# A change to a kernel

A Trainium2 kernel in raw Bass. Each change is traced through the code before it is run; then its result is given, and at the end why.

## The inputs

From the reference program:

~~~python
D_MODEL = 1024
BATCH = 1
SEQ = 256
DEPTH = 2
N_HEADS = 16
HEAD_DIM = D_MODEL // N_HEADS
ROPE_DIM = HEAD_DIM // 4
ROPE_THETA = 500000.0
NSA_KV_HEADS = 4
NSA_GROUP = N_HEADS // NSA_KV_HEADS
CMP_BLOCK = 32
CMP_STRIDE = 16
CMP_HIDDEN = 256
SEL_BLOCK = 64
SEL_TOPK = 16
WINDOW = 512
NSA_Q_CHUNK = 128
NSA_Q_DIM = N_HEADS * HEAD_DIM
NSA_KV_DIM = NSA_KV_HEADS * HEAD_DIM
NSA_IN = NSA_Q_DIM + 6 * NSA_KV_DIM + 3 * N_HEADS
MOBA_BLOCK = 256
MOBA_TOPK = 3
MOBA_Q_CHUNK = 64
D_FF = -(-8 * D_MODEL // (3 * 256)) * 256
ALPHA = (2 * DEPTH) ** 0.25
BETA = (8 * DEPTH) ** -0.25
N_NSA = (DEPTH + 1) // 2
N_MOBA = DEPTH // 2
LN_EPS = 1e-5
LARGE = 1e30
kernel_name = 'hybrid_nsa_moba_deepnorm'
~~~

The reference program's inputs, by name, type and shape:

~~~text
x: float32 [1, 256, 1024]
positions: int32 [1, 256]
nsa_w_in: float32 [1, 1024, 2608]
nsa_w_o: float32 [1, 1024, 1024]
nsa_ck_pos: float32 [1, 32, 64]
nsa_ck_w1: float32 [1, 2048, 256]
nsa_ck_w2: float32 [1, 256, 64]
nsa_cv_pos: float32 [1, 32, 64]
nsa_cv_w1: float32 [1, 2048, 256]
nsa_cv_w2: float32 [1, 256, 64]
moba_w_in: float32 [1, 1024, 3072]
moba_w_o: float32 [1, 1024, 1024]
ffn_wg: float32 [2, 1024, 2816]
ffn_wu: float32 [2, 1024, 2816]
ffn_wd: float32 [2, 2816, 1024]
ln1_g: float32 [2, 1024]
ln1_b: float32 [2, 1024]
ln2_g: float32 [2, 1024]
ln2_b: float32 [2, 1024]
~~~

## The kernel

This version passes the check below. Parts that the changes do not touch are left out, as marked.

~~~python
import math
from contextlib import ExitStack
import numpy as np
import concourse.bass as bass
from concourse import mybir
S = 256
D = 1024
HD = 64
NH = 16
KV = 4
HALF = 2
P = 128
KT = D // P
FF = 2816
FC = 256
NFC = FF // FC
CB = 32
CS = 16
NCMP = (S - CB) // CS + 1
HID = 256
ROPE = HD // 4
THETA = 500000.0
ALPHA = (2 * 2) ** 0.25
EPS = 1e-5
SCALE = HD ** -0.5
NEG = -1e30
UNIT = 2048
SLOTS = 3
NSA_CHUNKS = 5
MOBA_CHUNKS = 6
U_NSA = 0
U_WO0 = U_NSA + 2 * NSA_CHUNKS
U_FF0 = U_WO0 + 4
U_MOBA = U_FF0 + 3 * NFC
U_WO1 = U_MOBA + 2 * MOBA_CHUNKS
U_FF1 = U_WO1 + 4
UNITS = U_FF1 + 3 * NFC
NSA_JOBS = 16
MOBA_JOBS = 8
JOBS = NSA_JOBS + MOBA_JOBS
def build(nc, x_rows, x_cols, stream, w_gates, w1, w2, cpos, positions, norms, out):
# ... lines 42 to 45 left out
    ALU = mybir.AluOpType
    ACT = mybir.ActivationFunctionType
    AX = mybir.AxisListType
    with ExitStack() as ctx:
        def sb(name, shape, dt=f32):
            return ctx.enter_context(nc.sbuf_tensor(name, shape, dt))
        def sem(name):
            return ctx.enter_context(nc.semaphore(name))
        raw = sb("raw", [P, SLOTS, UNIT])
        w_hi = sb("w_hi", [P, SLOTS, UNIT], f32r)
        w_lo = sb("w_lo", [P, SLOTS, UNIT], f32r)
        x = sb("x", [P, HALF, D])
        a_hi = sb("a_hi", [P, HALF, KT, P], f32r)
# ... lines 59 to 61 left out
        rows = sb("rows", [P, 2, HALF, 512])
        twice = sb("twice", [P, HALF, 8, 2, HD])
        arena = sb("arena", [P, 8192])
        values = arena[:, 0:3072].rearrange("p (h n) -> p h n", h=HALF)
        probs = arena[:, 3072:4608].rearrange("p (b n) -> p b n", b=2)
        probsT = arena[:, 4608:6144].rearrange("p (b n) -> p b n", b=2)
        silu = arena[:, 6144:6656].rearrange("p (h n) -> p h n", h=HALF)
        h_rows = arena[:, 6656:7168].rearrange("p (h n) -> p h n", h=HALF)
        hid_rep = arena[:, 6656:7168].rearrange("p (m b n) -> p m b n", m=2, b=2)
        e_cmp = arena[:, 7168:7680].rearrange("p (h n c) -> p h n c", h=HALF, c=16)
        e_cmpT = arena[:, 7680:8192].rearrange("p (b h r) -> p b h r", b=2, h=HALF)
        w1_sb = arena[:, :].rearrange("p (a j n) -> p a j n", a=2, n=HID)
        gain = sb("gain", [P, 2, D])
        h_hi = sb("h_hi", [P, HALF, 2, P], f32r)
        h_lo = sb("h_lo", [P, HALF, 2, P], f32r)
        blocks = sb("blocks", [P, 2, CS, KV, NCMP])
        hidT = sb("hidT", [P, 2, 2, KV, 16])
        w2k_sb = sb("w2k_sb", [P, 2, 2, HD])
        w2v_sb = sb("w2v_sb", [P, 2, HD])
        wg_raw = sb("wg_raw", [P, KT, 48])
        wg_hi = sb("wg_hi", [P, KT, 48], f32r)
        wg_lo = sb("wg_lo", [P, KT, 48], f32r)
        cpos_sb = sb("cpos_sb", [P, 2, CS])
        kcz = sb("kcz", [P, KV, 2, 16])
        vcz = sb("vcz", [P, 2, 8, HD])
        cmp_stat = sb("cmp_stat", [P, 4, HALF * NH])
        gates = sb("gates", [P, HALF, NH, 3])
        neg_max = sb("neg_max", [P, JOBS, HALF, 2])
        sums = sb("sums", [P, JOBS, HALF, 2])
        coef = sb("coef", [P, JOBS, HALF, 2])
        pos_i = sb("pos_i", [P, HALF], i32)
        pos_f = sb("pos_f", [P, HALF])
        inv = sb("inv", [P, 16])
        phase = sb("phase", [P, 2, 16])
        ang = sb("ang", [P, 3, HALF, 16])
        cos2 = sb("cos2", [P, HALF, 16])
        sin2 = sb("sin2", [P, HALF, 16])
        turn = sb("turn", [P, 2, HALF, 8, 16])
# ... lines 100 to 110 left out
        ps = ctx.enter_context(nc.psum_tensor("ps", [P, 8, 512], f32))
        raw_in = [sem(f"raw_in{s}") for s in range(SLOTS)]
        hi_ready = sem("hi_ready")
        lo_ready = sem("lo_ready")
        w_used = sem("w_used")
        xT_in = [sem(f"xT_in{h}") for h in range(HALF)]
        x_in = sem("x_in")
# ... lines 118 to 122 left out
        a_lo_ready = sem("a_lo_ready")
# ... lines 124 to 148 left out
        max_ready = sem("max_ready")
        p_ready = sem("p_ready")
        p_scaled = sem("p_scaled")
        pT_done = sem("pT_done")
        pT_ready_a = sem("pT_ready_a")
        pT_ready_v = sem("pT_ready_v")
        pv_done = sem("pv_done")
        silu_ready = sem("silu_ready")
        h_ready = sem("h_ready")
        hT_done = sem("hT_done")
        h_hi_ready = sem("h_hi_ready")
        h_lo_ready = sem("h_lo_ready")
        half_sums = sem("half_sums")
        var_ready = sem("var_ready")
        rstd_ready = sem("rstd_ready")
        x_ready = sem("x_ready")
        xT_done = sem("xT_done")
        v_step = sem("v_step")
        g_step = sem("g_step")
        stored = sem("stored")
        block = ctx.enter_context(nc.Block())
        SMALL = 6
        A_X, A_O0, A_N0, A_N1, A_O1 = 2, 10, 14, 18, 26
        KC, VC, Q0, Q1, KS, KW, MQ0, MQ1, MK0, MK1 = range(10)
        def nsa_job(i):
            t, branch = i // 2, i % 2
            s = branch * KV + t // 2
            return t, s, (128 * s + 64, 128 * s), branch == 0, branch == 1
        def moba_job(i):
            return i, i, (192 * i, 192 * i + 64), True, True
        NSA = dict(jobs=NSA_JOBS, job=nsa_job, j0=0, a0=A_X)
        MOBA = dict(jobs=MOBA_JOBS, job=moba_job, j0=NSA_JOBS, a0=A_N1)
        MOBA_BANKS = [0, 2, 0, 2, 6, 6]
        SUM_BANK = [0, 4, 0, 4]
        acc_flat = ps[:, :, :].rearrange("p b n -> p (b n)")
        x_cols_raw = twice[:, :, :, :, :].rearrange("p h g t d -> p h (g t d)")
        set_ps = ps[:, 4:6, :].rearrange("p b (t r) -> p (b t) r", r=S)
        hT_ps = ps[:, 2, :].rearrange("p (h t r) -> p h t r", h=HALF, t=2)
        def out_ps(t):
            return ps[:, 6 + t % 2, 0:S].rearrange("p (h r) -> p h r", h=HALF)
        win_ps = ps[:, 2:4, :].rearrange("p b (t r) -> p (b t) r", r=S)
        def set_target(k, lo, hi):
            if k in (Q0, Q1, MQ0, MQ1):
                i = k % 2 if k >= MQ0 else k - Q0
                return qT[lo:hi, 4 * i:4 * i + 4, :]
            i = (k - KS) if k < MQ0 else k - MK0
            return kz[lo:hi, 4 * i:4 * i + 4, lo // HD, :]
        @block.sync
        def _(sp):
# ... lines 198 to 202 left out
            with sp.Fori(1, UNITS // SLOTS) as t:
                for s in range(SLOTS):
                    sp.wait_ge(lo_ready, (t - 1) * SLOTS + s + 1)
                    unit = stream[bass.ds(t * SLOTS + s, 1), :, :].rearrange("a p n -> (a p) n")
                    sp.dma_start(raw[:, s, :], unit).then_inc(raw_in[s], 16)
            for part in range(4):
                sp.wait_ge(x_ready, 12 + part + 1)
# ... lines 210 to 215 left out
            def link(ins):
                steps[0] += 1
                ins.then_inc(g_step, 1)
                gp.wait_ge(g_step, steps[0])
# ... lines 220 to 249 left out
            def load_gain(l):
                gp.dma_start(gain[:, 0, :], norms[l, 0:1, :].to_broadcast([P, D])).then_inc(gain_in, 16)
                gp.dma_start(gain[:, 1, :], norms[l, 1:2, :].to_broadcast([P, D])).then_inc(gain_in, 16)
            def roots(l):
                for half in range(HALF):
                    gp.wait_ge(var_ready, 2 * l + half + 1)
                    link(nc.gpsimd.tensor_scalar(var_eps[:, l, half:half + 1], mean_var[:, l, half, 1:2],
                                                 1.0, EPS, ALU.mult, ALU.add))
                    nc.gpsimd.tensor_tensor(rstd[:, l, half:half + 1], var_eps[:, l, half:half + 1],
                                            minus_half[:, :], ALU.pow).then_inc(rstd_ready, 1)
                if l < 3:
                    gp.wait_ge(x_ready, 4 * (l + 1))
                    load_gain(l + 1)
# ... lines 263 to 272 left out
        def _(act):
# ... lines 274 to 279 left out
            units = [0]
            def copy(dst, src, scale=1.0):
                return nc.scalar.activation(dst, src, ACT.Copy, scale=scale)
            def round_unit(s, arrived, used):
                act.wait_ge(raw_in[s], arrived)
                if used is not None:
                    act.wait_ge(w_used, used)
                copy(w_hi[:, s, :], raw[:, s, :]).then_inc(hi_ready, 1)
            def round_to(end):
                for u in range(units[0], end):
                    round_unit(u % SLOTS, 16 * (u // SLOTS + 1), u - SLOTS + 1 if u >= SLOTS else None)
                units[0] = max(units[0], end)
            def write_twice(b, lo, hi):
                for t in range(2):
                    last = copy(twice[:, :, lo:hi, t, :],
                                rows[:, b, :, HD * lo:HD * hi].rearrange("p h (g d) -> p h g d", d=HD))
                return last
            def copy_set(k):
                act.wait_ge(turned, k + 1)
                if k == Q0:
                    act.wait_ge(consts, 2)
                copy(set_target(k, 0, HD), (win_ps if k == KW else set_ps)[0:HD]).then_inc(set_a, 1)
            def x_hi(half):
                act.wait_ge(xT_in[half], 16)
                copy(a_hi[:, half, :, :].rearrange("p k r -> p (k r)"), x_cols_raw[:, half, :]).then_inc(a_hi_ready, 1)
            x_hi(0)
            round_to(2)
# ... lines 307 to 312 left out
            act.wait_ge(small_in, 16 * SMALL)
            copy(wg_hi[:, :, :], wg_raw[:, :, :]).then_inc(wg_hi_ready, 1)
            round_to(4)
            act.wait_ge(w_used, 2)
            copy(rows[:, 0, :, :], ps[:, 0:2, :]).then_inc(evac, 1)
            round_to(5)
            act.wait_ge(evac, 1)
            act.wait_ge(a_lo_ready, A_X)
            write_twice(0, 4, 8)
            act.wait_ge(roped, 1)
            write_twice(0, 0, 4).then_inc(twice_ready, 1)
            round_to(6)
            act.wait_ge(w_used, 4)
            copy(rows[:, 1, :, :], ps[:, 2:4, :], SCALE).then_inc(evac, 1)
            round_to(8)
            act.wait_ge(w_used, 6)
            copy(rows[:, 0, :, :], ps[:, 0:2, :], SCALE).then_inc(evac, 1)
            copy_set(Q0)
            round_to(9)
# ... lines 332 to 339 left out
            round_to(10)
            act.wait_ge(w_used, 8)
            copy(rows[:, 1, :, :], ps[:, 2:4, :]).then_inc(evac, 1)
            copy_set(Q1)
            act.wait_ge(roped, 4)
# ... lines 345 to 353 left out
            act.wait_ge(e_cmpT_done, 1)
            copy(e_cmpT, ps[:, 0, :].rearrange("p (b h r) -> p b h r", b=2, h=HALF)).then_inc(e_cmpT_ready, 1)
            copy_set(KS)
            copy_set(KW)
            act.dma_start(x[:, :, :], x_rows).then_inc(x_in, 16)
            round_to(U_WO0 + 2)
            def attend(jobs, job, j0, a0, evacuate_values):
                def exp(i):
                    b = i % 2
                    act.wait_ge(max_ready, j0 + i + 1)
                    if i >= 2:
                        act.wait_ge(pT_done, j0 + i - 1)
                    for half in range(HALF):
                        keys = P * (half + 1)
                        for h in range(2):
                            at = 2 * P * half + h * keys
                            last = nc.scalar.activation(probs[:, b, at:at + keys],
                                                        ps[:, 2 - 2 * half + b, h * keys:(h + 1) * keys], ACT.Exp,
                                                        bias=neg_max[:, j0 + i, half, h:h + 1],
                                                        accum_out=sums[:, j0 + i, half, h:h + 1])
                    last.then_inc(p_ready, 1)
                def outputs_hi(i):
                    act.wait_ge(pv_done, j0 + i + 1)
                    t = job(i)[0]
                    copy(a_hi[:, :, t, :], out_ps(t)).then_inc(a_hi_ready, 1)
                exp(0)
                exp(1)
                evacuate_values()
                for i in range(jobs):
                    act.wait_ge(pT_done, j0 + i + 1)
                    if i >= 2:
                        act.wait_ge(pv_done, j0 + i - 1)
                    copy(probsT[:, i % 2, 0:512], ps[:, 4, :]).then_inc(pT_ready_a, 1)
                    if i >= 2 and job(i - 2)[4]:
                        outputs_hi(i - 2)
                    if i + 2 < jobs:
                        exp(i + 2)
                for i in range(jobs - 2, jobs):
                    if job(i)[4]:
                        outputs_hi(i)
            def norm_hi(l):
                for half in range(HALF):
                    for part in range(2):
                        act.wait_ge(xT_done, 4 * l + 2 * half + part + 1)
                        copy(a_hi[:, half, 4 * part:4 * part + 4, :],
                             ps[:, 4 - SUM_BANK[l] + 2 * half + part, :].rearrange("p (k r) -> p k r", k=4)
                             ).then_inc(a_hi_ready, 1)
            def ffn(u0, c0):
                def silu_of(c, whole):
                    act.wait_ge(w_used, whole)
                    nc.scalar.activation(silu[:, :, :], ps[:, 0:2, 0:FC], ACT.Silu).then_inc(silu_ready, 1)
                def hidden_hi(c):
                    act.wait_ge(hT_done, c0 + c + 1)
                    copy(h_hi[:, :, :, :], hT_ps).then_inc(h_hi_ready, 1)
                def round_in(c, j):
                    round_unit((u0 + j) % SLOTS, ((u0 + j) // SLOTS + 1) * 16 + c * 16, 3 * c + (u0 + j - 2))
                silu_of(0, u0 + 2)
                round_to(u0 + 4)
                hidden_hi(0)
                round_to(u0 + 5)
                with act.Fori(1, NFC - 1) as c:
                    round_in(c, 2)
                    silu_of(c, 3 * c + (u0 + 1))
                    round_in(c, 3)
                    hidden_hi(c)
                    round_in(c, 4)
                units[0] = u0 + 3 * (NFC - 1) + 2
                c = NFC - 1
                round_to(u0 + 3 * c + 3)
                silu_of(c, u0 + 3 * c + 1)
                round_to(min(UNITS, u0 + 3 * c + 4))
                hidden_hi(c)
                round_to(min(UNITS, u0 + 3 * c + 5))
            def nsa_values():
                act.wait_ge(w_used, U_WO0)
                act.wait_ge(v_zero, 1)
                copy(values[:, :, 0:1024].rearrange("p h (n t d) -> p h n t d", t=2, d=HD)[:, :, :, 1, :],
                     ps[:, 6:8, :].rearrange("p h (n d) -> p h n d", d=HD)).then_inc(evac, 1)
            def moba_values(n):
                act.wait_ge(w_used, U_MOBA + 2 * (4 + n) + 2)
                tiles = values[:, :, 768 * n:768 * (n + 1)].rearrange("p h (t c) -> p h t c", c=192)
                sums_of = ps[:, 6:8, :].rearrange("p h (t j d) -> p h t j d", j=2, d=HD)
                for j in range(2):
                    last = copy(tiles[:, :, :, 128 * j:128 * j + HD], sums_of[:, :, :, j, :])
                last.then_inc(evac, 1)
            attend(**NSA, evacuate_values=nsa_values)
            round_to(U_FF0 + 3)
            norm_hi(0)
            ffn(U_FF0, 0)
            round_to(U_MOBA + 3)
            norm_hi(1)
            for n in range(MOBA_CHUNKS - 1):
                if 2 <= n:
                    copy_set(MQ0 + n - 2)
                round_to(min(U_MOBA + 2 * n + 4, U_WO1 + 2))
                act.wait_ge(w_used, U_MOBA + 2 * n + 2)
                b = n % 2
                if n in (2, 3):
                    act.wait_ge(turned, MQ0 + n - 1)
                if n < 4:
                    copy(rows[:, b, :, :], ps[:, 2 * b:2 * b + 2, :], SCALE if n < 2 else 1.0).then_inc(evac, 1)
                else:
                    act.wait_ge(v_zero, 2)
# ... lines 457 to 465 left out
        def _(dve):
            steps = [0]
            units = [0]
            def link(ins):
                steps[0] += 1
                ins.then_inc(v_step, 1)
                dve.wait_ge(v_step, steps[0])
            def step(ins):
                steps[0] += 1
                ins.then_inc(v_step, 1)
                return steps[0]
            def minus(dst, a, b):
                return nc.vector.tensor_tensor(dst, a, b, ALU.subtract)
            def rest_of_unit(s, rounded):
                dve.wait_ge(hi_ready, rounded)
                minus(w_lo[:, s, :], raw[:, s, :], w_hi[:, s, :].bitcast(f32)).then_inc(lo_ready, 1)
            def rest_to(end):
                for u in range(units[0], end):
                    rest_of_unit(u % SLOTS, u + 1)
                units[0] = max(units[0], end)
            def rotate(b, chunks, count, heads):
                dve.wait_ge(evac, chunks)
                r = rows[:, b, :, 0:heads * HD].rearrange("p h (n d) -> p h n d", d=HD)
                t, u = turn[:, 0, :, 0:heads, :], turn[:, 1, :, 0:heads, :]
                def wide(table, lo, hi):
                    return table[:, :, lo:hi].unsqueeze(2).to_broadcast([P, HALF, heads, hi - lo])
                nc.vector.tensor_tensor(t, r[:, :, :, 0:16], wide(cos2, 0, 16), ALU.mult)
                nc.vector.tensor_tensor(u[:, :, :, 0:8], r[:, :, :, 8:16], wide(sin2, 0, 8), ALU.mult)
                link(nc.vector.tensor_tensor(u[:, :, :, 8:16], r[:, :, :, 0:8], wide(sin2, 8, 16), ALU.mult))
                nc.vector.tensor_tensor(r[:, :, :, 0:16], t, u, ALU.add).then_inc(roped, 1)
                dve.wait_ge(roped, count)
            def copy_set(k):
                dve.wait_ge(turned, k + 1)
                nc.vector.tensor_copy(set_target(k, HD, P), (win_ps if k == KW else set_ps)[HD:P]).then_inc(set_v, 1)
            def x_lo(half):
                dve.wait_ge(a_hi_ready, half + 1)
                minus(a_lo[:, half, :, :].rearrange("p k r -> p (k r)"), x_cols_raw[:, half, :],
                      a_hi[:, half, :, :].rearrange("p k r -> p (k r)").bitcast(f32)).then_inc(a_lo_ready, 1)
            x_lo(0)
            rest_to(2)
# ... lines 506 to 513 left out
            ROUND = 1.5 * 2.0 ** 23
# ... lines 515 to 522 left out
            LIMIT = 3.1415925
            nc.vector.tensor_scalar(ang[:, 1], ang[:, 0], LIMIT, -LIMIT, ALU.min, ALU.max).then_inc(angles_ready, 1)
            rest_to(3)
            dve.wait_ge(wg_hi_ready, 1)
            minus(wg_lo[:, :, :], wg_raw[:, :, :], wg_hi[:, :, :].bitcast(f32)).then_inc(wg_lo_ready, 1)
            dve.wait_ge(sincos_ready, 1)
            nc.vector.tensor_copy(cos2[:, :, 0:8], ang[:, 2, :, 8:16])
# ... lines 530 to 572 left out
            link(nc.vector.tensor_reduce(cmp_stat[:, 0, :].rearrange("p (h n) -> p h n", h=HALF), e_cmp, AX.X, ALU.max))
            minus(e_cmp, e_cmp, cmp_stat[:, 0, :].rearrange("p (h n) -> p h n", h=HALF).unsqueeze(3).to_broadcast([P, HALF, NH, 16])).then_inc(s_cmp_ready, 1)
            rest_to(11)
            dve.wait_ge(e_cmp_ready, 1)
# ... lines 577 to 587 left out
            rest_to(12)
            def attend(jobs, job, j0, a0):
                def row_maxima(i):
                    b = i % 2
                    dve.wait_ge(s_ready, j0 + i + 1)
                    for half in range(HALF):
                        keys = P * (half + 1)
                        last = nc.vector.tensor_reduce(
                            neg_max[:, j0 + i, half, :],
                            ps[:, 2 - 2 * half + b, 0:2 * keys].rearrange("p (h k) -> p h k", h=2), AX.X, ALU.max, negate=True)
                    last.then_inc(max_ready, 1)
                def scale_probs(i):
                    dve.wait_ge(p_ready, j0 + i + 1)
                    link(nc.vector.reciprocal(coef[:, j0 + i, :, :], sums[:, j0 + i, :, :]))
                    if j0 == 0:
                        t, branch = i // 2, i % 2
                        link(nc.vector.tensor_tensor(coef[:, i, :, :], coef[:, i, :, :],
                                                     gates[:, :, 2 * t:2 * t + 2, 1 + branch], ALU.mult))
                    for half in range(HALF):
                        keys = P * (half + 1)
                        for h in range(2):
                            at = slice(2 * P * half + h * keys, 2 * P * half + (h + 1) * keys)
                            last = nc.vector.tensor_scalar(probs[:, i % 2, at], probs[:, i % 2, at],
                                                           coef[:, j0 + i, half, h:h + 1], None, ALU.mult)
                    last.then_inc(p_scaled, 1)
                def outputs_lo(i):
                    t = job(i)[0]
                    dve.wait_ge(a_hi_ready, a0 + t + 1)
                    minus(a_lo[:, :, t, :], out_ps(t), a_hi[:, :, t, :].bitcast(f32)).then_inc(a_lo_ready, 1)
                row_maxima(0)
                row_maxima(1)
                scale_probs(0)
                for i in range(jobs):
                    if i + 2 < jobs:
                        row_maxima(i + 2)
                    dve.wait_ge(pT_done, j0 + i + 1)
                    if i >= 2:
                        dve.wait_ge(pv_done, j0 + i - 1)
                    nc.vector.tensor_copy(probsT[:, i % 2, 512:768], ps[:, 5, 0:256]).then_inc(pT_ready_v, 1)
                    if i + 1 < jobs:
                        scale_probs(i + 1)
                    if i >= 2 and job(i - 2)[4]:
                        outputs_lo(i - 2)
                for i in range(jobs - 2, jobs):
                    if job(i)[4]:
                        outputs_lo(i)
            def norm(l, whole, a0):
                def add_residual(half, part):
                    at = slice(512 * part, 512 * (part + 1))
                    return step(nc.vector.scalar_tensor_tensor(x[:, half, at], x[:, half, at], ALPHA,
                                                               ps[:, SUM_BANK[l] + 2 * half + part, :], ALU.mult, ALU.add))
                def statistics(half, added):
                    for part in range(2):
                        dve.wait_ge(v_step, added[part])
                        last = step(nc.vector.bn_stats(bn[:, part, :], x[:, half, 512 * part:512 * (part + 1)]))
                    dve.wait_ge(v_step, last)
                    nc.vector.bn_aggr(mean_var[:, l, half, :], bn[:, :, :].rearrange("p a b -> p (a b)")).then_inc(var_ready, 1)
                    dve.wait_ge(var_ready, 2 * l + half + 1)
                def finish(half):
                    for part in range(2):
                        at = slice(512 * part, 512 * (part + 1))
                        last = step(nc.vector.scalar_tensor_tensor(x[:, half, at], x[:, half, at], mean_var[:, l, half, 0:1],
                                                                   gain[:, 0, at], ALU.subtract, ALU.mult))
                    dve.wait_ge(rstd_ready, 2 * l + half + 1)
                    dve.wait_ge(v_step, last)
                    for part in range(2):
                        at = slice(512 * part, 512 * (part + 1))
                        nc.vector.scalar_tensor_tensor(x[:, half, at], x[:, half, at], rstd[:, l, half:half + 1],
                                                       gain[:, 1, at], ALU.mult, ALU.add).then_inc(x_ready, 1)
                def columns_lo(half, part):
                    dve.wait_ge(a_hi_ready, a0 + 2 * half + part + 1)
                    minus(a_lo[:, half, 4 * part:4 * part + 4, :],
                          ps[:, 4 - SUM_BANK[l] + 2 * half + part, :].rearrange("p (k r) -> p k r", k=4),
                          a_hi[:, half, 4 * part:4 * part + 4, :].bitcast(f32)).then_inc(a_lo_ready, 1)
                dve.wait_ge(half_sums, l + 1)
                dve.wait_ge(gain_in, 32 * (l + 1))
                if l == 0:
                    dve.wait_ge(x_in, 16)
                added = [add_residual(0, 0), add_residual(0, 1)]
                statistics(0, added)
                finish(0)
                dve.wait_ge(w_used, whole)
                added = [add_residual(1, 0), add_residual(1, 1)]
                if l < 3:
                    columns_lo(0, 0)
                    columns_lo(0, 1)
                statistics(1, added)
                finish(1)
                if l < 3:
                    columns_lo(1, 0)
                    columns_lo(1, 1)
            def ffn(u0, c0):
                def hidden(c):
                    dve.wait_ge(silu_ready, c0 + c + 1)
                    nc.vector.tensor_tensor(h_rows[:, :, :], silu[:, :, :], ps[:, 0:2, FC:2 * FC],
                                            ALU.mult).then_inc(h_ready, 1)
                def hidden_lo(c):
                    dve.wait_ge(h_hi_ready, c0 + c + 1)
                    minus(h_lo[:, :, :, :], hT_ps, h_hi[:, :, :, :].bitcast(f32)).then_inc(h_lo_ready, 1)
                def rest_in(c, j):
                    rest_of_unit((u0 + j) % SLOTS, 3 * c + (u0 + j + 1))
                hidden(0)
                rest_to(u0 + 4)
                hidden_lo(0)
                rest_to(u0 + 5)
                with dve.Fori(1, NFC - 1) as c:
                    rest_in(c, 2)
                    hidden(c)
                    rest_in(c, 3)
                    hidden_lo(c)
                    rest_in(c, 4)
                units[0] = u0 + 3 * (NFC - 1) + 2
                c = NFC - 1
                rest_to(u0 + 3 * c + 3)
                hidden(c)
                rest_to(min(UNITS, u0 + 3 * c + 4))
                hidden_lo(c)
                rest_to(min(UNITS, u0 + 3 * c + 5))
            attend(**NSA)
            rest_to(U_FF0 + 2)
            norm(0, U_FF0, A_O0)
            rest_to(U_FF0 + 3)
            ffn(U_FF0, 0)
            norm(1, U_MOBA, A_N0)
            rest_to(U_MOBA + 3)
            for n in range(MOBA_CHUNKS - 1):
                if 2 <= n:
                    copy_set(MQ0 + n - 2)
                rest_to(min(U_MOBA + 2 * n + 4, U_WO1 + 2))
                if n < 4:
                    rotate(n % 2, NSA_CHUNKS + n + 1, NSA_CHUNKS - 1 + n + 1, 8)
                rest_to(min(U_MOBA + 2 * n + 5, U_WO1 + 2))
            copy_set(MK1)
            rest_to(U_WO1 + 2)
            attend(**MOBA)
            rest_to(U_FF1 + 2)
            norm(2, U_FF1, A_O1)
            rest_to(U_FF1 + 3)
            ffn(U_FF1, NFC)
            norm(3, UNITS, None)
        @block.tensor
        def _(pe):
            def product(dst, hi, lo, m_hi, m_lo, start, stop):
                nc.tensor.matmul(dst, hi, m_hi, start=start, stop=False)
                nc.tensor.matmul(dst, hi, m_lo, start=False, stop=False)
                return nc.tensor.matmul(dst, lo, m_hi, start=False, stop=stop)
            def rows_by_weights(u, unit, half, bank):
                s = u % SLOTS
                for k in range(4):
                    at = slice(512 * k, 512 * (k + 1))
                    kt = 4 * unit + k
                    last = product(ps[:, bank, :], a_hi[:, half, kt, :], a_lo[:, half, kt, :],
                                   w_hi[:, s, at], w_lo[:, s, at], start=kt == 0, stop=kt == KT - 1)
                return last
            def chunk(u, banks, count=None, last_use=True):
                for unit in range(2):
                    pe.wait_ge(lo_ready, (u if count is None else count) + unit + 1)
                    for half in range(HALF):
                        last = rows_by_weights(u + unit, unit, half, banks[half])
                    last.then_inc(w_used, 1)
            def half_chunk(u, unit):
                pe.wait_ge(lo_ready, u + unit + 1)
                for half in range(HALF):
                    last = rows_by_weights(u + unit, unit, half, 6 + half)
                last.then_inc(w_used, 1)
            def first_chunk(u, ready, l):
                for half in range(HALF):
                    if l is not None:
                        for part in range(2):
                            pe.wait_ge(x_ready, 4 * l + 2 * half + part + 1)
                            for k in range(4 * part, 4 * part + 4):
                                at = 512 * (4 - SUM_BANK[l]) + 1024 * half + P * k
                                last = nc.tensor.transpose(acc_flat[:, at:at + P], x[:, half, P * k:P * (k + 1)], ident[:, :])
                            last.then_inc(xT_done, 1)
                    for unit in range(2):
                        if l is None:
                            pe.wait_ge(a_lo_ready, half + 1)
                        else:
                            pe.wait_ge(a_lo_ready, ready + 2 * half + unit + 1)
                        pe.wait_ge(lo_ready, u + unit + 1)
                        last = rows_by_weights(u + unit, unit, half, half)
                        if half == 1:
                            last.then_inc(w_used, 1)
            def set_free(k):
                if k > Q0:
                    pe.wait_ge(set_a, k - 2)
                pe.wait_ge(set_v, k)
            def turn_rows(k, b):
                for t in range(4):
                    for half in range(HALF):
                        last = nc.tensor.transpose(set_ps[:, t, P * half:P * (half + 1)],
                                                   rows[:, b, half, P * t:P * (t + 1)], ident[:, :])
                last.then_inc(turned, 1)
            def turn_twice(g0, dst):
                for g in range(KV):
                    for half in range(HALF):
                        last = nc.tensor.transpose(dst[:, g, P * half:P * (half + 1)],
                                                   twice[:, half, g0 + g, :, :].rearrange("p t d -> p (t d)"), ident[:, :])
                last.then_inc(turned, 1)
# ... lines 787 to 863 left out
            def turn_probs(i_all):
# ... lines 865 to 877 left out
                last.then_inc(pT_done, 1)
            def weigh_values(job, j0, i, a0):
                t, _, cols, first, last_one = job(i)
                b = i % 2
                pe.wait_ge(pT_ready_a, j0 + i + 1)
                pe.wait_ge(pT_ready_v, j0 + i + 1)
                if t >= 2 and first:
                    pe.wait_ge(a_lo_ready, a0 + t - 1)
                dst = ps[:, 6 + t % 2, 0:S]
                if j0 == 0 and first:
                    nc.tensor.matmul(dst, vcz[:, t // 4, 2 * (t % 4):2 * (t % 4) + 2, :].rearrange("p n d -> p (n d)"),
                                     e_cmpT[:, t // 4, :, :].rearrange("p h r -> p (h r)"), start=True, stop=False)
                for h in range(2):
                    c = slice(cols[h], cols[h] + P)
                    nc.tensor.matmul(dst, values[:, 0, c], probsT[:, b, S * h:S * (h + 1)],
                                     start=j0 > 0 and h == 0, stop=False)
                    last = nc.tensor.matmul(dst[:, P:S], values[:, 1, c], probsT[:, b, 512 + P * h:512 + P * (h + 1)],
                                            start=False, stop=last_one and h == 1)
                last.then_inc(pv_done, 1)
            def attend(jobs, job, j0, a0, u):
                for i in range(jobs):
                    if i + 2 < jobs:
                        scores(job, j0, i + 2)
                    else:
                        if i == jobs - 2:
                            pe.wait_ge(lo_ready, u + 1)
                            pe.wait_ge(a_lo_ready, a0 + 4)
                            pe.wait_ge(p_ready, j0 + jobs)
                        half = i - (jobs - 2)
                        last = rows_by_weights(u, 0, half, 2 * half)
                        if half == 1:
                            last.then_inc(w_used, 1)
                    turn_probs(j0 + i)
                    if i == 1:
                        pe.wait_ge(evac, NSA_CHUNKS + (MOBA_CHUNKS if j0 > 0 else 0))
                        if j0 == 0:
                            pe.wait_ge(e_cmpT_ready, 1)
                    if i >= 1:
                        weigh_values(job, j0, i - 1, a0)
                weigh_values(job, j0, jobs - 1, a0)
            def output_weights(u, a0):
                for half in range(HALF):
                    for unit, tiles, c in ((1, 0, 1), (2, 1, 0), (3, 1, 1)):
                        pe.wait_ge(lo_ready, u + unit + 1)
                        if tiles == 1:
                            pe.wait_ge(a_lo_ready, a0 + 8)
                        last = rows_by_weights(u + unit, tiles, half, 2 * half + c)
                        if half == 1:
                            last.then_inc(w_used, 1)
                    if half == 0:
                        last.then_inc(half_sums, 1)
            def ffn(u0, c0, ready, l):
                def down(s, start, stop):
                    for half in range(HALF):
                        for k in range(2):
                            for part in range(3):
                                for c in range(2):
                                    at = slice(1024 * k + 512 * c, 1024 * k + 512 * (c + 1))
                                    last = nc.tensor.matmul(
                                        ps[:, 4 + 2 * half + c, :], (h_hi, h_hi, h_lo)[part][:, half, k, :],
                                        (w_hi, w_lo, w_hi)[part][:, s, at],
                                        start=start and k == 0 and part == 0, stop=stop and k == 1 and part == 2)
                        if stop and half == 0:
                            last.then_inc(half_sums, 1)
                    last.then_inc(w_used, 1)
                def turn_hidden(c):
                    pe.wait_ge(h_ready, c0 + c + 1)
                    for half in range(HALF):
                        for t in range(2):
                            last = nc.tensor.transpose(hT_ps[:, half, t, :], h_rows[:, half, P * t:P * (t + 1)], ident[:, :])
                    last.then_inc(hT_done, 1)
                def step(c, start=False):
                    chunk(u0 + 2, (0, 1), count=3 * c + (u0 - 1))
                    pe.wait_ge(h_lo_ready, c0 + c)
                    pe.wait_ge(lo_ready, 3 * c + (u0 + 2))
                    down((u0 + 1) % SLOTS, start, False)
                    turn_hidden(c)
                first_chunk(u0, ready, l)
                turn_hidden(0)
                step(1, start=True)
                with pe.Fori(2, NFC) as c:
                    step(c)
                pe.wait_ge(h_lo_ready, c0 + NFC)
                pe.wait_ge(lo_ready, u0 + 3 * NFC)
                down((u0 + 3 * NFC - 1) % SLOTS, False, True)
            pe.wait_ge(e_cmpT_ready, 1)
            pe.wait_ge(set_a, KW - 1)
            pe.wait_ge(set_v, KW + 1)
            scores(nsa_job, 0, 0)
            scores(nsa_job, 0, 1)
            half_chunk(8, 1)
            attend(**NSA, u=U_WO0)
            output_weights(U_WO0, A_X)
            ffn(U_FF0, 0, A_O0, 0)
            for n in range(MOBA_CHUNKS - 1):
                if n == 0:
                    first_chunk(U_MOBA, A_N0, 1)
                else:
                    if n >= 2:
                        pe.wait_ge(evac, NSA_CHUNKS + n - 1)
                    b = MOBA_BANKS[n]
                    chunk(U_MOBA + 2 * n, (b, b + 1))
                if 1 <= n:
                    pe.wait_ge(roped, NSA_CHUNKS - 1 + n)
# ... lines 982 to 985 left out
            pe.wait_ge(evac, NSA_CHUNKS + 5)
            chunk(U_MOBA + 2 * 5, (6, 7))
            set_free(MK1 + 1)
            attend(**MOBA, u=U_WO1)
            output_weights(U_WO1, A_N1)
            ffn(U_FF1, NFC, A_O1, 2)
def _unit(block):
    return block.reshape(-1, P, block.shape[-1]).transpose(1, 0, 2).reshape(P, -1)
def _columns(w, lo, hi):
    return [_unit(w[512 * i:512 * (i + 1), lo:hi]) for i in range(2)]
def _output(w):
    cols = [_columns(w, 512 * c, 512 * (c + 1)) for c in range(2)]
    return [cols[c][tiles] for tiles in range(2) for c in range(2)]
def _network(wg, wu, wd):
    units = []
    for c in range(NFC):
        at = slice(FC * c, FC * (c + 1))
        units += _columns(np.concatenate([wg[:, at], wu[:, at]], axis=1), 0, 2 * FC)
        if c > 0:
            units.append(_unit(wd[FC * (c - 1):FC * c]))
    units.append(_unit(wd[FC * (NFC - 1):]))
    return units
def kernel(x, positions, nsa_w_in, nsa_w_o, nsa_ck_pos, nsa_ck_w1, nsa_ck_w2, nsa_cv_pos, nsa_cv_w1, nsa_cv_w2,
# ... lines 1009 to 1014 left out
    part = [w_in[:, kv + 256 * i:kv + 256 * (i + 1)] for i in range(6)]
# ... lines 1016 to 1024 left out
    def halves(w):
        return w.reshape(2, CS, HD, -1).transpose(0, 2, 1, 3).reshape(P, CS, -1)
# ... lines 1027 to 1041 left out
    for name, value in arrays.items():
        arrays[name] = np.ascontiguousarray(value)
        ins[name] = nc.dram_tensor(name, arrays[name].shape, mybir.dt.from_np(arrays[name].dtype),
                                   kind="ExternalInput").ap()
    out = nc.dram_tensor("out", [HALF, P, D], mybir.dt.float32, kind="ExternalOutput").ap()
# ... lines 1047 to 1051 left out
~~~

## The check

Each version is built for the chip and then run in the instruction-level simulator with its race detector on. The run must end, and the outputs must be finite and agree with the reference within bounds. A version can fail by a data race, a semaphore race, a deadlock, NaN or inf, wrong values, a read of memory that it has not written, or a refusal by the build. The simulator fills memory that was never written with NaN and refuses most reads of bytes that still belong to an earlier tile. The race detector takes semaphore waits and drains, with what follows from them, as order. Queue order serves between TensorE's matmuls and transposes, except in the row-tile case below; on another engine it does not order a compute instruction's write after an earlier compute instruction's read, whatever the distance. It also counts as data races, when nothing orders them, two engines on one PSUM bank and 32-partition quadrant, reads included; two matmuls from different row tiles of one tiling mode into one bank and quadrant; and two Pool instructions in which different Q7 cores both read or both write the same 16 partitions, the cores being counted from each operand's start partition. A wait on an engine's compute instruction covers its earlier compute instructions. Most reads of SBUF or PSUM bytes last written under another tensor's name are refused, padding included.

## Change 1, to the kernel above

~~~diff
--- before.py
+++ after.py
@@ -74,6 +74,8 @@
         gain = sb("gain", [P, 2, D])
         h_hi = sb("h_hi", [P, HALF, 2, P], f32r)
         h_lo = sb("h_lo", [P, HALF, 2, P], f32r)
+        last_hi = sb("last_hi", [P, HALF, 2, P], f32r)
+        last_lo = sb("last_lo", [P, HALF, 2, P], f32r)
         blocks = sb("blocks", [P, 2, CS, KV, NCMP])
         hidT = sb("hidT", [P, 2, 2, KV, 16])
         w2k_sb = sb("w2k_sb", [P, 2, 2, HD])
@@ -158,7 +160,7 @@
         hT_done = sem("hT_done")
         h_hi_ready = sem("h_hi_ready")
         h_lo_ready = sem("h_lo_ready")
-        half_sums = sem("half_sums")
+        sums_done = sem("sums_done")
         var_ready = sem("var_ready")
         rstd_ready = sem("rstd_ready")
         x_ready = sem("x_ready")
@@ -399,12 +401,13 @@
                              ps[:, 4 - SUM_BANK[l] + 2 * half + part, :].rearrange("p (k r) -> p k r", k=4)
                              ).then_inc(a_hi_ready, 1)
             def ffn(u0, c0):
+                last_chunk = NFC - 1
                 def silu_of(c, whole):
                     act.wait_ge(w_used, whole)
                     nc.scalar.activation(silu[:, :, :], ps[:, 0:2, 0:FC], ACT.Silu).then_inc(silu_ready, 1)
                 def hidden_hi(c):
                     act.wait_ge(hT_done, c0 + c + 1)
-                    copy(h_hi[:, :, :, :], hT_ps).then_inc(h_hi_ready, 1)
+                    copy(last_hi[:, :, :, :] if c is last_chunk else h_hi[:, :, :, :], hT_ps).then_inc(h_hi_ready, 1)
                 def round_in(c, j):
                     round_unit((u0 + j) % SLOTS, ((u0 + j) // SLOTS + 1) * 16 + c * 16, 3 * c + (u0 + j - 2))
                 silu_of(0, u0 + 2)
@@ -418,7 +421,7 @@
                     hidden_hi(c)
                     round_in(c, 4)
                 units[0] = u0 + 3 * (NFC - 1) + 2
-                c = NFC - 1
+                c = last_chunk
                 round_to(u0 + 3 * c + 3)
                 silu_of(c, u0 + 3 * c + 1)
                 round_to(min(UNITS, u0 + 3 * c + 4))
@@ -631,14 +634,20 @@
                 for i in range(jobs - 2, jobs):
                     if job(i)[4]:
                         outputs_lo(i)
-            def norm(l, whole, a0):
+            def norm(l, u, a0):
+                def quarter_sums(half, part):
+                    if half == 1 and (part == 1 or l % 2 == 0):
+                        dve.wait_ge(w_used, u - 1 + part)
+                    else:
+                        dve.wait_ge(sums_done, 5 * (l // 2) + 2 * (l % 2) + 2 * half + part + 1)
                 def add_residual(half, part):
                     at = slice(512 * part, 512 * (part + 1))
+                    quarter_sums(half, part)
                     return step(nc.vector.scalar_tensor_tensor(x[:, half, at], x[:, half, at], ALPHA,
                                                                ps[:, SUM_BANK[l] + 2 * half + part, :], ALU.mult, ALU.add))
-                def statistics(half, added):
+                def statistics(half):
                     for part in range(2):
-                        dve.wait_ge(v_step, added[part])
+                        dve.wait_ge(v_step, add_residual(half, part))
                         last = step(nc.vector.bn_stats(bn[:, part, :], x[:, half, 512 * part:512 * (part + 1)]))
                     dve.wait_ge(v_step, last)
                     nc.vector.bn_aggr(mean_var[:, l, half, :], bn[:, :, :].rearrange("p a b -> p (a b)")).then_inc(var_ready, 1)
@@ -659,31 +668,30 @@
                     minus(a_lo[:, half, 4 * part:4 * part + 4, :],
                           ps[:, 4 - SUM_BANK[l] + 2 * half + part, :].rearrange("p (k r) -> p k r", k=4),
                           a_hi[:, half, 4 * part:4 * part + 4, :].bitcast(f32)).then_inc(a_lo_ready, 1)
-                dve.wait_ge(half_sums, l + 1)
                 dve.wait_ge(gain_in, 32 * (l + 1))
                 if l == 0:
                     dve.wait_ge(x_in, 16)
-                added = [add_residual(0, 0), add_residual(0, 1)]
-                statistics(0, added)
+                statistics(0)
                 finish(0)
-                dve.wait_ge(w_used, whole)
-                added = [add_residual(1, 0), add_residual(1, 1)]
                 if l < 3:
                     columns_lo(0, 0)
+                    rest_to(u + 2)
                     columns_lo(0, 1)
-                statistics(1, added)
+                statistics(1)
                 finish(1)
                 if l < 3:
                     columns_lo(1, 0)
                     columns_lo(1, 1)
             def ffn(u0, c0):
+                last_chunk = NFC - 1
                 def hidden(c):
                     dve.wait_ge(silu_ready, c0 + c + 1)
                     nc.vector.tensor_tensor(h_rows[:, :, :], silu[:, :, :], ps[:, 0:2, FC:2 * FC],
                                             ALU.mult).then_inc(h_ready, 1)
                 def hidden_lo(c):
                     dve.wait_ge(h_hi_ready, c0 + c + 1)
-                    minus(h_lo[:, :, :, :], hT_ps, h_hi[:, :, :, :].bitcast(f32)).then_inc(h_lo_ready, 1)
+                    hi, lo = (last_hi[:, :, :, :], last_lo[:, :, :, :]) if c is last_chunk else (h_hi[:, :, :, :], h_lo[:, :, :, :])
+                    minus(lo, hT_ps, hi.bitcast(f32)).then_inc(h_lo_ready, 1)
                 def rest_in(c, j):
                     rest_of_unit((u0 + j) % SLOTS, 3 * c + (u0 + j + 1))
                 hidden(0)
@@ -697,17 +705,18 @@
                     hidden_lo(c)
                     rest_in(c, 4)
                 units[0] = u0 + 3 * (NFC - 1) + 2
-                c = NFC - 1
+                c = last_chunk
                 rest_to(u0 + 3 * c + 3)
                 hidden(c)
                 rest_to(min(UNITS, u0 + 3 * c + 4))
                 hidden_lo(c)
                 rest_to(min(UNITS, u0 + 3 * c + 5))
             attend(**NSA)
-            rest_to(U_FF0 + 2)
+            rest_to(U_FF0 + 1)
             norm(0, U_FF0, A_O0)
             rest_to(U_FF0 + 3)
             ffn(U_FF0, 0)
+            rest_to(U_MOBA + 1)
             norm(1, U_MOBA, A_N0)
             rest_to(U_MOBA + 3)
             for n in range(MOBA_CHUNKS - 1):
@@ -720,7 +729,7 @@
             copy_set(MK1)
             rest_to(U_WO1 + 2)
             attend(**MOBA)
-            rest_to(U_FF1 + 2)
+            rest_to(U_FF1 + 1)
             norm(2, U_FF1, A_O1)
             rest_to(U_FF1 + 3)
             ffn(U_FF1, NFC)
@@ -916,29 +925,26 @@
                         weigh_values(job, j0, i - 1, a0)
                 weigh_values(job, j0, jobs - 1, a0)
             def output_weights(u, a0):
+                pe.wait_ge(lo_ready, u + 2)
                 for half in range(HALF):
-                    for unit, tiles, c in ((1, 0, 1), (2, 1, 0), (3, 1, 1)):
-                        pe.wait_ge(lo_ready, u + unit + 1)
-                        if tiles == 1:
-                            pe.wait_ge(a_lo_ready, a0 + 8)
-                        last = rows_by_weights(u + unit, tiles, half, 2 * half + c)
-                        if half == 1:
-                            last.then_inc(w_used, 1)
-                    if half == 0:
-                        last.then_inc(half_sums, 1)
+                    last = rows_by_weights(u + 1, 0, half, 2 * half + 1)
+                last.then_inc(w_used, 1)
+                pe.wait_ge(a_lo_ready, a0 + 8)
+                for half in range(HALF):
+                    for c in range(2):
+                        pe.wait_ge(lo_ready, u + c + 3)
+                        last = rows_by_weights(u + 2 + c, 1, half, 2 * half + c)
+                        last.then_inc(w_used if half == 1 else sums_done, 1)
             def ffn(u0, c0, ready, l):
-                def down(s, start, stop):
+                def down_part(s, half, k, hi, lo, start, stop, c):
+                    at = slice(1024 * k + 512 * c, 1024 * k + 512 * (c + 1))
+                    return product(ps[:, 4 + 2 * half + c, :], hi[:, half, k, :], lo[:, half, k, :],
+                                   w_hi[:, s, at], w_lo[:, s, at], start=start, stop=stop)
+                def down(s, start):
                     for half in range(HALF):
                         for k in range(2):
-                            for part in range(3):
-                                for c in range(2):
-                                    at = slice(1024 * k + 512 * c, 1024 * k + 512 * (c + 1))
-                                    last = nc.tensor.matmul(
-                                        ps[:, 4 + 2 * half + c, :], (h_hi, h_hi, h_lo)[part][:, half, k, :],
-                                        (w_hi, w_lo, w_hi)[part][:, s, at],
-                                        start=start and k == 0 and part == 0, stop=stop and k == 1 and part == 2)
-                        if stop and half == 0:
-                            last.then_inc(half_sums, 1)
+                            for c in range(2):
+                                last = down_part(s, half, k, h_hi, h_lo, start and k == 0, False, c)
                     last.then_inc(w_used, 1)
                 def turn_hidden(c):
                     pe.wait_ge(h_ready, c0 + c + 1)
@@ -950,16 +956,37 @@
                     chunk(u0 + 2, (0, 1), count=3 * c + (u0 - 1))
                     pe.wait_ge(h_lo_ready, c0 + c)
                     pe.wait_ge(lo_ready, 3 * c + (u0 + 2))
-                    down((u0 + 1) % SLOTS, start, False)
+                    down((u0 + 1) % SLOTS, start)
                     turn_hidden(c)
                 first_chunk(u0, ready, l)
                 turn_hidden(0)
                 step(1, start=True)
-                with pe.Fori(2, NFC) as c:
+                with pe.Fori(2, NFC - 1) as c:
                     step(c)
+                c = NFC - 1
+                s_before, s_last = (u0 + 3 * c + 1) % SLOTS, (u0 + 3 * c + 2) % SLOTS
+                chunk(u0 + 3 * c - 1, (0, 1))
+                pe.wait_ge(h_lo_ready, c0 + c)
+                pe.wait_ge(lo_ready, u0 + 3 * c + 2)
+                for cols in range(2):
+                    down_part(s_before, 0, 0, h_hi, h_lo, False, False, cols)
+                turn_hidden(c)
+                for cols in range(2):
+                    down_part(s_before, 0, 1, h_hi, h_lo, False, False, cols)
                 pe.wait_ge(h_lo_ready, c0 + NFC)
                 pe.wait_ge(lo_ready, u0 + 3 * NFC)
-                down((u0 + 3 * NFC - 1) % SLOTS, False, True)
+                for cols in range(2):
+                    for k in range(2):
+                        last = down_part(s_last, 0, k, last_hi, last_lo, False, k == 1, cols)
+                    last.then_inc(sums_done, 1)
+                for k in range(2):
+                    for cols in range(2):
+                        last = down_part(s_before, 1, k, h_hi, h_lo, False, False, cols)
+                last.then_inc(w_used, 1)
+                for cols in range(2):
+                    for k in range(2):
+                        last = down_part(s_last, 1, k, last_hi, last_lo, False, k == 1, cols)
+                    last.then_inc(sums_done if cols == 0 else w_used, 1)
             pe.wait_ge(e_cmpT_ready, 1)
             pe.wait_ge(set_a, KW - 1)
             pe.wait_ge(set_v, KW + 1)
~~~

### Trace

1. The diff, in order.
 - `last_hi`, `last_lo`: two new SBUF tensors `[P, HALF, 2, P]` f32r.
 - `half_sums` becomes `sums_done`.
 - ACT `ffn`: chunk 10 is copied into `last_hi`.
 - DVE `norm`: waits per quarter of the sums; residual adds move into `statistics`; `rest_to(u + 2)` sits between `columns_lo(0, 0)` and `columns_lo(0, 1)`.
 - DVE `ffn`: chunk 10's low part goes to `last_lo`; the `rest_to` calls before `norm` change.
 - PE `output_weights`: new order, `sums_done` +2.
 - PE `ffn`: `down` uses `product`; the loop stops before chunk 10, which is written out; `sums_done` +3, banks 4 to 7.

2. Constants: U_WO0=10, U_FF0=14, U_MOBA=47, U_WO1=59, U_FF1=63, UNITS=96, NFC=11.

3. Is `c is last_chunk` chosen rightly? `c = last_chunk` gives the same object. Chunk 0 and the Fori value are different objects. Only the tail uses the new buffers, on both ACT and DVE. `last_hi` is written by `hidden_hi(10)` and `last_lo` by `hidden_lo(10)`. PE reads them after `pe.wait_ge(h_lo_ready, c0 + NFC)`, and DVE had waited for `h_hi_ready`. Writers precede readers.

4. Do the tail's slots match? With c=10, `chunk(u0 + 29)` has slot (u0+2)%3, as in `step`, and waits for lo_ready u0+30 and u0+31. `s_before` is (u0+31)%3, the down weights of chunk 9; `s_last` is (u0+32)%3, those of chunk 10. The waits u0+32 and u0+33 cover them. The loop now gives c=2..9, and the tail is 10. Start flags occur only in step 1 at k=0, once per bank; each bank's stop is on k=1 of `s_last`. Halves and columns each receive both k of both units.

5. Does moving the increment for unit u0+31 deadlock? After the tail's chunk, w_used is u0+31. `silu_of(10, u0+31)` passes; unit u0+33 needs u0+31 and passes. `hidden_hi(10)` needs hT_done, given by `turn_hidden(10)` before any later PE wait. DVE performs `hidden_lo(10)` before `rest_to(u0 + 35)`, so PE gets h_lo_ready, finishes half 0 and gives w_used u0+32. ACT can then round unit u0+34, whose slot is that of u0+31. The chain closes.

6. Does `turn_hidden(10)` overwrite bank 2 while chunk 9 is being read there? `pe.wait_ge(h_lo_ready, c0 + c)` means chunks 0..9 are done, ACT's read included. `h_hi` remains in use for half 1, but chunk 10 writes the other pair. Before the second network writes `h_hi` again, many PE completions have been waited for.

7. `sums_done` counts. Output projection: half 0 gives 1, 2; half 1 gives w_used 13, 14. `norm(0)` waits for 1, 2, then `u - 1 + part` = 13, 14. Network: 3, 4 for half 0, 5 for half 1 column 0, then w_used 47. `norm(1)` asks 2+1, 2+2, 2+2+1, then 47. For l=2 and l=3 the base is 5, giving 6, 7 and 8, 9, 10, with w_used 62, 63 and 96. All agree, and every increment comes from PE, whose matmuls the Trainium skill (TensorE page) says complete in program order.

8. PSUM banks. In `output_weights` unit 11 writes banks 1 and 3, where the last job's scores were; `pe.wait_ge(p_ready, j0 + jobs)` covers ACT, and DVE's maxima precede that. DVE reads bank 0 after sums_done 1 while PE writes bank 1, then 2 and 3: distinct. In `norm(0)` half 1's sums stay in banks 2 and 3 while PE transposes into 4, 5 and multiplies into bank 0, already read before x_ready. In `norm(1)` sums are in 4 to 7 and transposes in 0 to 3; bank 0 is rewritten only after a_lo_ready shows `columns_lo(0, 0)` done. No conflict.

9. Can DVE stall in `norm(0)`? `rest_to(15)` needs unit 14 rounded, hence w_used 12, given by unit 11 before the a_lo wait. PE needs lo_ready 14 for unit 13, met. ACT's `round_to(17)` needs w_used 14, which PE reaches. PE's `unit` 1 needs lo_ready 16: `rest_to(u + 2)` supplies it before `columns_lo(0, 1)`. For l=1 DVE already reached 49. ACT's lines around the second projection are left out.

10. `statistics`: each add is waited for on v_step before its `bn_stats`; `bn` is reused after the kept var_ready wait. `x` of half 1 is separate from what PE transposes for half 0. These close.

11. Does the new space fit? Each new tensor takes 2·2·128·4 = 2048 bytes, 4096 together. Bytes per partition:
 - `raw`, `w_hi`, `w_lo` 73728; `x`, `a_hi` 16384; subtotal 90112.
 - `a_lo` (as `a_hi`) 8192; `qT` with 8 tiles of 256, 8192; `kz` with 8·2·256, 16384; subtotal 122880. Their declarations are left out; the extents follow from `set_target` and the uses of `a_lo`, at 4 bytes per element assumed.
 - `rows`, `twice` 16384; `arena` 32768; `gain` 8192; subtotal 180224.
 - `h_hi`, `h_lo` 4096; `blocks` 7680; `hidT` 1024; `w2k_sb` 1024; `w2v_sb` 512; `wg_*` 4608; subtotal 199168.
 - `cpos_sb` 128; `kcz` 512; `vcz` 4096; `cmp_stat` 512; `gates` 384; `neg_max`, `sums`, `coef` 1152; subtotal 205952.
 - `pos_*` 16; `inv` 64; `phase` 128; `ang` 384; `cos2`, `sin2` 256; `turn` 2048; subtotal 208848.
 - `ident` 512 (128 columns, fp32); `bn`, `mean_var`, `var_eps`, `rstd`, `minus_half` about 180; subtotal about 209540.

12. The Trainium skill (SBUF page) gives 224 KiB active less 16 KiB descriptor scratch, about 208 KiB = 212992 bytes. Before: at least about 209540, fits with at most some 3450 left. After: at least about 213636, over by at least about 640. Even without the small statistics the sum is 208848 + 512 + 4096 = 213456, still over. All named tensors live in one ExitStack, so nothing is freed for reuse. The remaining doubt is the element size of `qT`/`kz` and how the left-out part of `kernel` constructs `nc`.

13. Weighing. Order, counts, slots and banks all close; the riskiest new access is PE's `last_hi`/`last_lo` read, closed by `pe.wait_ge(h_lo_ready, c0 + NFC)`. The single fault found is space: 4096 new bytes against at most about 3450 free, met at allocation before anything runs. The forecast is a refusal by the build for lack of SBUF, with doubt from the left-out declarations.

Verdict before the run: the build refuses it (chance of passing: 36 in 100).

### Result

The version was refused by the build.

~~~text
AssertionError: ran out of SBUF while allocating tensor turn (dt.float32[128, 2, 2, 8, 16]); need 2048B, have 1888B (base=227456, top=229344)
  line 1074, in kernel: build(nc, ins["x_rows"], ins["x_cols"], ins["stream"], ins["w_gates"],
  line 101, in build: turn = sb("turn", [P, 2, HALF, 8, 16])
  line 51, in sb: return ctx.enter_context(nc.sbuf_tensor(name, shape, dt))
~~~

## Trying a fix

Steps 11 and 12 found it: `last_hi` and `last_lo` add 4096 bytes, so `turn` needs 2048B with 1888B left. A repair must supply storage free from `turn_hidden(10)` until `norm_hi`; parts of `a_hi` and `a_lo`, already f32r, are free there and return all 4096 bytes.

~~~diff
--- before.py
+++ after.py
@@ -75,6 +75,6 @@
         h_hi = sb("h_hi", [P, HALF, 2, P], f32r)
         h_lo = sb("h_lo", [P, HALF, 2, P], f32r)
-        last_hi = sb("last_hi", [P, HALF, 2, P], f32r)
-        last_lo = sb("last_lo", [P, HALF, 2, P], f32r)
+        last_hi = a_hi[:, :, 0:2, :]
+        last_lo = a_lo[:, :, 0:2, :]
         blocks = sb("blocks", [P, 2, CS, KV, NCMP])
         hidT = sb("hidT", [P, 2, 2, KV, 16])
~~~

Allocation returns to the passing version's total. The new risk is overwriting live columns: the tail's `chunk` is their last reader and precedes the `hT_done` increment that `hidden_hi(10)` awaits; `hidden_lo(10)` follows through `h_hi_ready`. The next writes follow `xT_done`, given after PE's last `down_part`. Both views keep the shape `[P, HALF, 2, P]`. The remaining doubt is the left-out declaration of `a_lo`, likely before this line, and any race hidden by the refusal. Chance of passing: 87 in 100.

The patched version passed the check.

The run confirms that the build accepts the reused space and that the check finds no race or wrong value; the patched version was not run on a chip. It cures the fault and keeps the split buffers. It gives up separate storage, but the existing `hT_done` wait already orders the reuse. The f32r type of `a_lo` was inferred from its uses. For the second network no `norm_hi` follows. The try's "must" is too strict: freeing enough bytes in other tensors would also answer the refusal, and the storage is needed only until PE's last `down_part`.

## Why change 1 failed

The rule is plain capacity: tensors entered in one `ExitStack` hold their bytes to the end, so the allocations together must not reach past the top that the build reports. Before the change the base at the failing allocation would have been 223360, which leaves 3936 bytes after it for the remaining tensors. That margin is what protected these lines, and it is smaller than the growth.

On a chip. The build refuses this version, so no program exists and nothing reaches a chip.

The trace in hindsight. Steps 11 and 12 decided it, and they hold. The recount gives 208848 through `turn`, hence 206800 before it, and 210896 with the new bytes. If the 16384 scratch bytes lie below the tensors, the message's base means 211072 allocated, 176 more, likely padding or small left-out tensors. Step 12's limit of 212992 follows the skill page; on that same reading the message's top gives 212960. Step 11 rested on left-out declarations of `a_lo`, `qT`, `kz` and `ident`, with 4-byte elements assumed; the message bears out the size of the first three closely. Step 13's doubt about space is settled. The patched version keeps the failing one's waits, slots and banks, and the check finds no fault in them.

To carry over. When a change adds SBUF tensors to a kernel whose allocations all live in one `ExitStack`, add up the bytes per partition against the usable limit, inferring undeclared shapes from their slices; here 4096 bytes were enough to overflow.
